# A change to a kernel

A Trainium2 kernel in Tile. Each change is traced through the code before it is run; then its result is given, and at the end why.

## The inputs

From the reference program:

~~~python
D_MODEL = 1024
BATCH = 1
SEQ = 1024
DEPTH = 1
GRID_W = 64
CTX_LEN = 256
D_SSD = D_MODEL
SSD_HEADDIM = 64
SSD_HEADS = D_SSD // SSD_HEADDIM
SSD_GROUPS = 4
SSD_HEADS_PER_GROUP = SSD_HEADS // SSD_GROUPS
SSD_STATE = 128
CONV_W = 5
CHUNK = 128
CONV_DIM = D_SSD + 2 * SSD_GROUPS * SSD_STATE
D_FOURIER = D_MODEL // 2
FOURIER_GROUPS = 4
FOURIER_CH = D_FOURIER // FOURIER_GROUPS
D_MIX = D_SSD + D_FOURIER
D_PROJ = D_SSD + CONV_DIM + 2 * SSD_HEADS + D_FOURIER
N_EXPERT_GROUPS = 4
EXPERTS_PER_GROUP = 8
N_EXPERTS = N_EXPERT_GROUPS * EXPERTS_PER_GROUP
TOP_K_INNER = 2
D_EXPERT = D_MODEL // 2
EXPERT_BLOCK = 128
EPS = 1e-6
kernel_name = 'hybrid_ssd_fourier_hmoe_dit_block'
_drawn_inputs = setup_inputs
def setup_inputs(seed: int = 0) -> dict:
    key = jax.random.key(seed)
    ks = jax.random.split(key, 26)
    f32 = jnp.float32
    def nrm(k, shape, scale):
        return jax.random.normal(k, shape, f32) * scale
    def gain(k, shape):
        return 1.0 + 0.05 * jax.random.normal(k, shape, f32)
    dt0 = jnp.exp(jax.random.uniform(ks[10], (DEPTH, 2, SSD_HEADS), f32,
                                     math.log(1e-3), math.log(1e-1)))
    dt_bias = dt0 + jnp.log(-jnp.expm1(-dt0))
    a_log = jnp.log(jax.random.uniform(ks[11], (DEPTH, 2, SSD_HEADS), f32, 1.0, 16.0))
    return {
        'x': nrm(ks[0], (BATCH, SEQ, D_MODEL), 1.0),
        'c': nrm(ks[1], (BATCH, D_MODEL), 1.0),
        'ctx': nrm(ks[2], (BATCH, CTX_LEN, D_MODEL), 1.0),
        'c_ctx': nrm(ks[3], (D_MODEL,), 1.0),
        'w_mod': nrm(ks[4], (DEPTH, D_MODEL, 6 * D_MODEL), D_MODEL ** -0.5),
        'b_mod': nrm(ks[5], (DEPTH, 6 * D_MODEL), 0.02),
        'norm1': gain(ks[6], (DEPTH, D_MODEL)),
        'w_in': nrm(ks[7], (DEPTH, D_MODEL, D_PROJ), D_MODEL ** -0.5),
        'conv_w': nrm(ks[8], (DEPTH, CONV_W, CONV_DIM), CONV_W ** -0.5),
        'conv_b': nrm(ks[9], (DEPTH, CONV_DIM), 0.02),
        'dt_bias': dt_bias,
        'a_log': a_log,
        'd_skip': gain(ks[12], (DEPTH, SSD_HEADS)),
        'ssd_norm': gain(ks[13], (DEPTH, D_SSD)),
        'w_four': nrm(ks[14], (DEPTH, FOURIER_GROUPS, FOURIER_CH, FOURIER_CH), FOURIER_CH ** -0.5),
        'w_out': nrm(ks[15], (DEPTH, D_MIX, D_MODEL), D_MIX ** -0.5),
        'norm2': gain(ks[16], (DEPTH, D_MODEL)),
        'w_rg': nrm(ks[17], (DEPTH, D_MODEL, N_EXPERT_GROUPS), D_MODEL ** -0.5),
        'b_rg': nrm(ks[18], (DEPTH, N_EXPERT_GROUPS), 0.01),
        'w_re': nrm(ks[19], (DEPTH, N_EXPERT_GROUPS, D_MODEL, EXPERTS_PER_GROUP), D_MODEL ** -0.5),
        'b_re': nrm(ks[20], (DEPTH, N_EXPERT_GROUPS, EXPERTS_PER_GROUP), 0.01),
        'w_eg': nrm(ks[21], (DEPTH, N_EXPERTS, D_MODEL, D_EXPERT), D_MODEL ** -0.5),
        'w_eu': nrm(ks[22], (DEPTH, N_EXPERTS, D_MODEL, D_EXPERT), D_MODEL ** -0.5),
        'w_ed': nrm(ks[23], (DEPTH, N_EXPERTS, D_EXPERT, D_MODEL), D_EXPERT ** -0.5),
        'final_norm': gain(ks[24], (D_MODEL,)),
    }
def setup_inputs(seed=0):
    import zlib
    import numpy as np
    out = dict(_drawn_inputs(seed))
    spreads = {}
    factors = {'d_skip': 5.047, 'b_rg': 3.161, 'b_re': 3.959}
    for name, (base, spread) in spreads.items():
        noise = np.random.default_rng([zlib.crc32(name.encode()), seed]).standard_normal(out[name].shape)
        drawn = base * np.exp(spread * noise) if base else spread * noise
        out[name] = jnp.asarray(drawn.astype(out[name].dtype))
    for name, factor in factors.items():
        out[name] = (out[name] * factor).astype(out[name].dtype)
    return out
~~~

## The kernel

This version passes the check below. Parts that the changes do not touch are left out, as marked.

~~~python
import itertools
from contextlib import ExitStack
import concourse.bass as bass
import concourse.tile as tile
from concourse import mybir
from concourse._compat import with_exitstack
F32 = mybir.dt.float32
F32R = mybir.dt.float32r
I32 = mybir.dt.int32
AF = mybir.ActivationFunctionType
ALU = mybir.AluOpType
AX = mybir.AxisListType
PSUM = bass.MemoryType.PSUM
DRAM = bass.MemoryType.DRAM
P = 128
D = 1024
KT = D // P
L = 1024
LC = 256
NQ = (L + LC) // P
NLAT = L // P
EPS = 1e-6
COL_XS, COL_B, COL_C, COL_DT, COL_F = 1024, 2048, 2560, 3072, 3104
# ... lines 24 to 31 stand in the diff
NRAW = 12
NPRE = (10, 12)
AHEAD = 2
NSPL = 4
# ... lines 36 to 38 left out
def block_kernel(ctx: ExitStack, tc: tile.TileContext, A):
    nc = tc.nc
    V, S, G, T = nc.vector, nc.scalar, nc.gpsimd, nc.tensor
    const = ctx.enter_context(tc.tile_pool(name="const", bufs=1))
    ps = ctx.enter_context(tc.tile_pool(name="ps", bufs=8, space=PSUM))
    dram = ctx.enter_context(tc.tile_pool(name="dram", bufs=1, space=DRAM))
# ... lines 45 to 47 left out
    def row_ap(ap, n, parts=P):
        return bass.AP(tensor=ap.tensor, offset=ap.offset, ap=[[0, parts], [1, n]])
    phase1 = ctx.enter_context(ExitStack())
    wctx = ctx.enter_context(ExitStack())
    stream = wctx.enter_context(tc.tile_pool(name="stream", bufs=2, side="right"))
    begin = ctx.enter_context(ExitStack())
    rows = begin.enter_context(tc.tile_pool(name="rows", bufs=1, side="right"))
    ident0 = rows.tile([P, P], F32, name="ident0")
    nc.scalar.dma_start(ident0, A["k_ident"])
# ... lines 57 to 61 left out
    rows_c = rows.tile([16, P], F32, name="rows_c")
    for i, nm in enumerate(("c", "c_ctx")):
        nc.scalar.dma_start(rows_c[8 * i:8 * i + 8, :],
                            bass.AP(tensor=A[nm].tensor, offset=A[nm].offset, ap=[[P, 8], [1, P]]))
    rows_a = rows.tile([P, P], F32, name="rows_a")
    r = 0
    for nm, n in (("norm1", 8), ("ssd_norm", 8), ("conv_b", 16), ("conv_w", 80), ("b_mod", 16)):
        src = A[nm]
# ... lines 70 to 72 left out
    cols = const.tile([P, 144], F32, name="cols")
# ... lines 74 to 92 left out
    neg_half = const.tile([P, 10], F32, name="neg_half")
    V.memset(neg_half, -0.5)
    ones = const.tile([P, P], F32, name="ones")
    V.memset(ones, 1.0)
    def rsqrt_mean(out, ssq, n, eps, pool):
        t = pool.tile([P, out.shape[1]], F32, name="rs_t", bufs=2)
        V.tensor_scalar(t, ssq, 1.0 / n, eps, op0=ALU.mult, op1=ALU.add)
        G.tensor_tensor(out, t, neg_half[:, : out.shape[1]], op=ALU.pow)
    nc.gpsimd.dma_start(sel4, A["k_sel4"])
    nc.gpsimd.dma_start(tri, A["k_tri"])
    dsk = const.tile([P, 8], F32, name="dsk")
    for j in range(2):
        nc.gpsimd.dma_start(dsk[64 * j:64 * j + 64, :],
                            bass.AP(tensor=A["d_skip"].tensor, offset=A["d_skip"].offset + j, ap=[[0, 64], [2, 8]]))
    x_in = A["x"][0]
    ctx_in = A["ctx"][0]
    w_mod = A["w_mod"][0]
    w_in = A["w_in"][0]
    main = phase1.enter_context(tc.tile_pool(name="main", bufs=1))
    amod = main.tile([P, 2, 8], F32, name="amod")
    bmod = main.tile([P, 2, 8], F32, name="bmod")
    h_hi = main.tile([P, KT, L], F32R, name="h_hi")
    h_lo = main.tile([P, KT, L], F32R, name="h_lo")
    four_d = dram.tile([4, P, L], F32, name="four_d")
    mod_d = dram.tile([4, D], F32, name="mod_d")
    H0_d = dram.tile([P, 4, 2, 256], F32, name="H0_d")
    order = [(c, P) for g in range(4) for c in (COL_XS + g * 256, COL_XS + g * 256 + P, COL_B + g * P)]
    order.append((COL_DT, 32))
# ... lines 121 to 123 left out
    for g in range(4):
        order += [(g * 256 + m * P, P) for m in range(2)]
        if g < 3:
            order += [(c, P) for c in group_cols(g + 1)]
    order += [(COL_F + g * P, P) for g in range(4)]
    ready = []
    nload = [0]
    def load_w():
        if nload[0] == len(order):
            return
        col, n = order[nload[0]]
        nload[0] += 1
        raw = stream.tile([P, KT, P], F32, name="w_raw")
        nc.sync.dma_start(raw[:, :, :n], w_in[:, col:col + n].rearrange("(k p) n -> p k n", p=P))
        hi = stream.tile([P, KT, P], F32R, name="w_hi")
        lo = stream.tile([P, KT, P], F32R, name="w_lo")
        S.activation(hi[:, :, :n], raw[:, :, :n], AF.Copy)
        G.tensor_tensor(lo[:, :, :n], raw[:, :, :n], hi[:, :, :n].bitcast(F32), op=ALU.subtract)
        ready.append((col, hi, lo))
    def next_w(col):
        if not ready:
            load_w()
        c, hi, lo = ready.pop(0)
        assert c == col
# ... lines 148 to 159 left out
    def hb(ap):
        return ap[:, :, None].to_broadcast([P, ap.shape[1], 64])
# ... lines 162 to 188 left out
    MW = 256
    def mod_rows(wp, slices, bufs=2, lag=1):
        def finish(s, acc, bm, n2):
            r, cs = s * MW // D, s * MW % D
            pt = bank((1, MW))
            T.matmul(pt, ones[:, 0:1], acc, start=True, stop=True)
            mr = wp.tile([1, MW], F32, name="mr")
            V.tensor_add(mr, pt, bm)
            if r == 2:
                V.scalar_tensor_tensor(mr, mr, 1.0, n2, op0=ALU.add, op1=ALU.mult)
            stores.append((mod_d[r:r + 1, cs:cs + MW], mr))
        prev, stores = [], []
        for s in slices:
            r, cs = s * MW // D, s * MW % D
# ... lines 203 to 270 left out
        S.activation(dhi, pt, AF.Identity, bias=bmod[:, j, k:k + 1], scale=amod[:, j, k:k + 1])
# ... lines 272 to 279 left out
    def mod_cols(n):
# ... lines 281 to 289 left out
        for i in range(KT):
            c0 = 16 * n + 2 * i
# ... lines 292 to 339 left out
    def latent_h():
        for hf in range(2):
# ... lines 342 to 345 left out
            for k in range(KT):
                if hf == 0 and k == 4:
                    norm_in(6, NQ)
                ts = slice(hf * 512, (hf + 1) * 512)
# ... lines 350 to 378 left out
    def dt_path(dp):
# ... lines 380 to 390 left out
        W = NQ * 32
# ... lines 392 to 400 left out
        S.activation(ex, ex, AF.Exp, scale=-1.0)
# ... lines 402 to 414 left out
        V.scalar_tensor_tensor(acc, acc, 2.0, sr, op0=ALU.add, op1=ALU.mult)
# ... lines 416 to 421 left out
        cs, tot = bank((P, W)), bank((P, W))
# ... lines 423 to 453 left out
    def context_states(cw):
        prev = None
        def finish(g, pss):
            h0 = cw.tile([P, 2, 256], F32, name="h0c")
            for d in range(2):
                V.tensor_mul(hv(h0[:, d, :]), hv(pss[0][:, d * 256:(d + 1) * 256]),
                             hb(dec[:, d, 1 if d == 0 else 0, 4 * g:4 * g + 4]))
                V.tensor_add(h0[:, d, :], h0[:, d, :], pss[1][:, d * 256:(d + 1) * 256])
            nc.sync.dma_start(H0_d[:, g], h0)
# ... lines 463 to 479 left out
    def proj_group(g, st):
# ... lines 481 to 483 left out
        for col, key in zip(group_cols(g), ("x0", "x1", "B", "C")):
# ... lines 485 to 487 left out
            dst = st["xs"][int(key[1])] if key[0] == "x" else st[key]
# ... lines 489 to 587 left out
    def ssd_group(g, st):
# ... lines 589 to 592 left out
        tok = gb.tile([P, NLAT, 384], F32, name="tok")
# ... lines 594 to 665 left out
        def gate(j, m):
# ... lines 667 to 669 left out
            ts = slice(j * 512, (j + 1) * 512)
# ... lines 671 to 676 left out
        last = NLAT - 1
# ... lines 678 to 721 left out
    begin.close()
    cwx.close()
    ga_ctx = ctx.enter_context(ExitStack())
    ga = ga_ctx.enter_context(tc.tile_pool(name="ga", bufs=1, side="right"))
    dtc = ctx.enter_context(ExitStack())
    dp = dtc.enter_context(tc.tile_pool(name="dtp", bufs=1))
    sp = dtc.enter_context(tc.tile_pool(name="csp", bufs=2))
    mdq = dtc.enter_context(tc.tile_pool(name="mdq", bufs=1))
    weave((chain(dt_path(dp), context_rest(), context_states(sp)), 38.0), (proj_group(0, sts[0]), 4 * TILE_W),
          (mod_rows(mdq, range(4, 12), 6, 2), 18.0))
    dtc.close()
    cstage.close()
    gb = ssd_ctx.enter_context(tc.tile_pool(name="gb", bufs=1))
    wk = ssd_ctx.enter_context(tc.tile_pool(name="wk", bufs=2))
    for g in range(4):
        nxt, w = [proj_z(g, sts[g])], 2
        if g < 3:
            nxt.append(proj_group(g + 1, sts[g + 1]))
# ... lines 740 to 744 left out
    ssd_ctx.close()
    phase1.close()
    late = ctx.enter_context(tc.tile_pool(name="late", bufs=1))
    g2row = late.tile([P, D], F32, name="g2row")
    NTAB = NE + NFIX + NX
# ... lines 750 to 755 stand in the diff
    iot = late.tile([P, NE], F32, name="iot")
# ... lines 757 to 763 stand in the diff
    gates = late.tile([P, NLAT, 2], F32, name="gates")
    base = late.tile([P, NLAT + 1, NE], F32, name="base")
    moe_ctx = ctx.enter_context(ExitStack())
    raw_pool = moe_ctx.enter_context(tc.tile_pool(name="raw", bufs=1))
    places_free = list(range(NRAW))
    def new_raw(shape, dt=F32):
        n = places_free.pop(0)
        return n, raw_pool.tile(shape, dt, name="e_raw", tag=f"e_raw{n}")
    phase2 = ctx.enter_context(ExitStack())
# ... lines 773 to 780 stand in the diff
    def load_wo(j, pool, tag, bufs, eng):
        n, k2 = j // 6, j % 6 * 2
        wo_raw[j] = pool.tile([P, 2, 512], F32, name="wo_raw", tag=tag, bufs=bufs)
        eng.dma_start(wo_raw[j], A["w_out"][0, k2 * P:(k2 + 2) * P, n * 512:(n + 1) * 512]
                      .rearrange("(k p) n -> p k n", p=P))
    def split_wo(j):
        w, raw = wo[j], wo_raw[j]
        if j % 6 < 4:
            for i in range(2):
                sn = sn_cols[:, j % 6 * 2 + i:j % 6 * 2 + i + 1]
                S.activation(w[:, 0, i], raw[:, i], AF.Copy, scale=sn)
                V.scalar_tensor_tensor(w[:, 1, i], raw[:, i], sn, w[:, 0, i].bitcast(F32), op0=ALU.mult,
                                       op1=ALU.subtract)
        else:
            S.activation(w[:, 0], raw, AF.Copy)
            V.tensor_tensor(w[:, 1], raw, w[:, 0].bitcast(F32), op=ALU.subtract)
    def tokens(g):
        edge, pab = specs.pop(g)
        ft = fo.tile([P, L], F32, name="ft", bufs=2)
# ... lines 800 to 832 left out
        G.tensor_tensor(mlo, mx, mhi.bitcast(F32), op=ALU.subtract)
# ... lines 834 to 836 left out
    def prep_rs(c):
        pr = bank((P, 1))
        T.matmul(pr, reds.pop(c), ones[:, 0:1], start=True, stop=True)
        rss[c] = opl.tile([P, 1], F32, name="rs")
        rsqrt_mean(rss[c], pr, D, 4 * EPS, opl)
# ... lines 842 to 868 left out
                load_ga(3 + i)
            yield 0.1
    weave((four_back(), 24.0), (prep_first(), 1.3))
# ... lines 872 to 877 stand in the diff
    nc.sync.dma_start(wr[:, :, 0:4], A["w_rg"][0].rearrange("(k p) g -> p k g", p=P))
    for g in range(4):
        nc.sync.dma_start(wr[:, :, 4 + 8 * g:12 + 8 * g], A["w_re"][0, g].rearrange("(k p) e -> p k e", p=P))
    br = op.tile([P, 36], F32, name="br")
    nc.sync.dma_start(br[:, 0:4], row_ap(A["b_rg"], 4))
    nc.sync.dma_start(br[:, 4:36], row_ap(A["b_re"], 32))
    mrows = op.tile([16, P], F32, name="mrows")
    nc.sync.dma_start(mrows, mod_d[1:3, :].rearrange("r (k p) -> (r k) p", p=P))
    def prep_four(c):
        split_mix(four_d, c, 4, ow)
        x1s[c] = ow.tile([P, D], F32, name="x1", bufs=3)
        return nc.sync.dma_start(x1s[c], x_in[c * P:(c + 1) * P, :])
    last_load = prep_four(0)
    for i in range(3, 6):
        load_wo(WO_ORDER[6 + i], ow, ("x1T", "x1T", "x1")[i - 3], (2, 2, 3)[i - 3], nc.sync)
# ... lines 893 to 896 left out
    for j, nm in ((0, "g1row"), (2, "a2row"), (1, "s2row")):
        row[j] = op.tile([P, D], F32, name=nm)
        with tc.issue_after(last_load.ins):
            nc.sync.dma_start(row[j], mod_d[j:j + 1, :].to_broadcast([P, D]))
# ... lines 901 to 903 left out
    def router_weights():
# ... lines 905 to 907 left out
        V.tensor_tensor(wra, wr, mcol[:, 8:16, None].to_broadcast([P, KT, 36]), op=ALU.mult)
        pt = bank((P, 36))
        for k in range(KT):
            T.matmul(pt, mcol[:, k:k + 1].to_broadcast([P, P]), wr[:, k, :], start=(k == 0), stop=(k == KT - 1))
        V.tensor_add(br, br, pt)
# ... lines 913 to 922 stand in the diff
    MT = 0.65
    def product(units):
        for c, n, part in units:
            if (c, 8) in mh:
                parts[c] = mh.pop((c, 8)) + mh.pop((c, 4))
                sq2s[c] = ow.tile([P, 2], F32, name="sq2", bufs=3)
            ks = range(8, 12) if part else range(0, 8)
            pt = acc[n, part] = bank()
            if (c, n, part) == (NLAT - 1, 1, 1):
                t = ow.tile([P, 512], F32, name="mixt")
                V.tensor_scalar_mul(t, acc[n, 0], rss[c])
                mix_in(c, slice(n * 512, (n + 1) * 512), t)
# ... lines 935 to 940 left out
            if part:
                cs = slice(n * 512, (n + 1) * 512)
                t = ow.tile([P, 512], F32, name="mixt")
                if (c, n, part) == (NLAT - 1, 1, 1):
                    for i in range(2):
                        ci = slice(n * 512 + i * 256, n * 512 + (i + 1) * 256)
# ... lines 947 to 949 left out
                else:
                    S.activation(t, acc[n, 0], AF.Copy, scale=rss[c])
                    V.tensor_add(t, t, pt)
                    mix_in(c, cs, t)
                S.activation(t, x1s[c][:, cs], AF.Square, accum_out=sq2s[c][:, n:n + 1])
    def second_norm(c):
        ts = slice(c * P, (c + 1) * P)
        x1, sq2 = x1s[c], sq2s[c]
# ... lines 958 to 960 left out
    def second_mod(c):
        ts = slice(c * P, (c + 1) * P)
        x1, sq2 = x1s[c], sq2s[c]
# ... lines 964 to 970 left out
    def turn(c, halves=(0, 1)):
        if 0 in halves:
            x1Ts[c] = ow.tile([P, KT, P], F32, name="x1T")
# ... lines 974 to 980 left out
    def router(c, halves=(0, 1)):
# ... lines 982 to 989 left out
        if c % 2 == 0:
            lgs[c // 2] = ow.tile([P, 2, 36], F32, name="lg")
        lg = lgs[c // 2]
        V.scalar_tensor_tensor(lg[:, c % 2], pt, sq2s[c][:, 1:2], br, op0=ALU.mult, op1=ALU.add)
    def rt(n, name):
        return ow.tile([P, 2, n], F32, name=name, bufs=1)
    def bc(ap, n):
        return ap.to_broadcast([P, 2, n])
    def io(n):
        return iot[:, None, 0:n].to_broadcast([P, 2, n])
    def first_max(vals, n, name):
        m = rt(1, name + "_m")
        V.tensor_reduce(m, vals, axis=AX.X, op=ALU.max)
        t = rt(n, name + "_t")
        V.tensor_tensor(t, vals, bc(m, n), op=ALU.is_lt)
        V.scalar_tensor_tensor(t, t, 64.0, io(n), op0=ALU.mult, op1=ALU.add)
# ... lines 1006 to 1011 stand in the diff
        lgg = lg[:, :, 0:4]
        mg, ig = first_max(lgg, 4, "fg")
        eg = rt(4, "eg")
# ... lines 1015 to 1017 left out
        V.tensor_reduce(pg, eg, axis=AX.X, op=ALU.add)
        V.reciprocal(pg, pg)
        og = rt(4, "og")
        V.tensor_tensor(og, io(4), bc(ig, 4), op=ALU.is_equal)
        sl4 = ow.tile([P, 2, 4, 8], F32, name="sl4", bufs=1)
        V.tensor_tensor(sl4, lg[:, :, 4:36].rearrange("p c (g e) -> p c g e", g=4),
                        og[:, :, :, None].to_broadcast([P, 2, 4, 8]), op=ALU.mult)
        sl = rt(8, "sl")
        V.tensor_reduce(sl, sl4.rearrange("p c g e -> p c e g"), axis=AX.X, op=ALU.add)
# ... lines 1027 to 1030 left out
        V.tensor_tensor(o1, io(8), bc(i1, 8), op=ALU.is_equal)
# ... lines 1032 to 1036 left out
        V.tensor_tensor(o2, io(8), bc(i2, 8), op=ALU.is_equal)
        zs = rt(1, "zs")
        V.tensor_reduce(zs, es, axis=AX.X, op=ALU.add)
        V.reciprocal(zs, zs)
        V.tensor_tensor(es, es, bc(zs, 8), op=ALU.mult)
        pj = rt(2, "pj")
        st8 = rt(8, "st8")
        for j, o in enumerate((o1, o2)):
            V.tensor_tensor(st8, es, o, op=ALU.mult)
            V.tensor_reduce(pj[:, :, j:j + 1], st8, axis=AX.X, op=ALU.add)
        ps2 = rt(1, "ps2")
        V.tensor_reduce(ps2, pj, axis=AX.X, op=ALU.add)
        V.reciprocal(ps2, ps2)
        V.tensor_tensor(ps2, ps2, pg, op=ALU.mult)
        V.tensor_tensor(gates[:, c0:c0 + 2, :], pj, bc(ps2, 2), op=ALU.mult)
# ... lines 1052 to 1054 left out
        ohr = oh[:, c0:c0 + 2]
# ... lines 1056 to 1060 left out
    def places(r):
        c0 = 2 * r
        ohr = oh[:, c0:c0 + 2]
        bothf = boths.pop(r).rearrange("p c e -> p (c e)")
# ... lines 1065 to 1067 left out
        for i in range(2):
            V.tensor_add(base[:, c0 + i + 1, :], base[:, c0 + i, :], pp[:, (2 + i) * NE:(3 + i) * NE])
        pos = rt(NE, "pos")
        V.tensor_add(pos, base[:, c0:c0 + 2, :], pp[:, 0:2 * NE].rearrange("p (c e) -> p c e", e=NE))
        pm = ow.tile([P, 2, 2, NE], F32, name="pm", bufs=1)
# ... lines 1073 to 1079 stand in the diff
        ohs = ow.tile([P, 2, 2, P], F32, name="ohs", bufs=1)
        for i in range(2):
            for j in range(2):
                V.tensor_scalar(ohs[:, i, j], iotp, posj[:, c0 + i, j:j + 1], None, op0=ALU.is_equal)
        slotp[r] = ohs, rv
    def tables_of(r):
        ohs, rv = slotp.pop(r)
# ... lines 1087 to 1095 left out
    w_g, w_u, w_d = A["w_eg"][0], A["w_eu"][0], A["w_ed"][0]
    def load_part(e, i):
        w = (w_g, w_u, w_d)[i // 2]
        w = w[e] if isinstance(e, int) else w[bass.ds(e, 1)].rearrange("o k n -> (o k) n")
        place, raw = new_raw([P, 4, 512])
        if i < 4:
            load = nc.sync.dma_start(raw, w.rearrange("(p k) n -> p k n", p=P)[:, i % 2 * 4:i % 2 * 4 + 4, :])
        else:
            load = nc.sync.dma_start(raw.rearrange("p (k j) n -> p k (j n)", j=2),
                                     w[i % 2 * 2 * P:(i % 2 + 1) * 2 * P, :].rearrange("(k p) n -> p k n", p=P))
        loads.append(load.ins)
        if len(loads) > AHEAD:
            tc.add_manual_dep(load.ins, loads[-1 - AHEAD].name,
                              mybir.DependencyInfo(mybir.DependencyClass.Sync, mybir.DependencyReason.DATA),
# ... lines 1110 to 1121 stand in the diff
        b, f, f2 = group
        return [(b, 0), (f, 0), (f, 1), (b, 1), (f2, 0), (f2, 1), (b, 2), (f, 2), (f2, 2)]
    seq = [(st, 2 * u + i) for g in groups for st, u in units_of(g) for i in range(2)]
    weights, regs = {}, {}
    def load_ahead(upto=NE, n=None):
        for j in range(len(weights), n or len(seq)):
            st, i = seq[j]
            if st >= upto or not places_free:
                break
            if st >= K0 and st not in regs:
                col = steps[st][0]
                regs[st] = nc.values_load(perm[0:1, col:col + 1], engines=[mybir.EngineType.SP], min_val=0,
                                          max_val=NE - 1)
            weights[st, i] = load_part(regs.get(st, st), i)
# ... lines 1136 to 1141 stand in the diff
    mid_c = [[(c, n, part) for n in range(2) for part in range(2)] for c in range(1, N1)]
    last_c = [(c, n, part) for n in range(2) for c in (N1, N1 + 1) for part in range(2)]
    def end_tile(c):
        second_norm(c)
        if c < NLAT - 1:
            second_mod(c)
        if c + 2 < NLAT:
# ... lines 1149 to 1151 left out
    def at(t, f, *args):
        tasks.append((t, f, args))
# ... lines 1154 to 1176 left out
    for i, dt in enumerate(itertools.chain(*(product(u) for u in (first_c, *mid_c, last_c)))):
        now += dt
        if i % 4 == 3:
            next(g2gen, None)
        while tasks and tasks[0][0] <= now + 0.01:
            _, f, args = tasks.pop(0)
            f(*args)
    second_norm(NLAT - 1)
# ... lines 1185 to 1188 left out
    nc.sync.dma_start(g2row, mod_d[3:4, :].to_broadcast([P, D]))
    load_ahead(K0, NPRE[0])
    turn(NLAT - 1, [1])
    router(NLAT - 1, [1])
    route(3)
    second_mod(NLAT - 1)
    load_ahead(K0, NPRE[1])
# ... lines 1196 to 1201 stand in the diff
    def tmp(shape, name, dt=F32):
        return mp.tile(shape, dt, name=name, bufs=1)
    def sums(row, name):
        t = tmp([P, 2, NE], name)
        V.tensor_copy(t[:, 0], row)
        for i, d in enumerate((1, 2, 4, 8, 16)):
            a, b = t[:, i % 2], t[:, (i + 1) % 2]
            V.tensor_copy(b[:, 0:d], a[:, 0:d])
            V.tensor_add(b[:, d:], a[:, d:], a[:, 0:NE - d])
        return t[:, 1]
# ... lines 1212 to 1224 stand in the diff
        V.scalar_tensor_tensor(key, base[0:NE, NLAT, :], float(NE), iot[0:NE], op0=ALU.mult, op1=ALU.subtract)
        V.tensor_scalar(key[:, 0:K0], iot[0:NE, 0:K0], -1.0, -float(NE), op0=ALU.mult, op1=ALU.add)
        kc, rc = tmp([NE, 1], "rk_kc"), tmp([NE, 1], "rk_rc")
        V.tensor_mul(t, key, eye)
        V.tensor_reduce(kc, t, axis=AX.X, op=ALU.add)
        V.tensor_scalar(t, key, kc, None, op0=ALU.is_gt)
        V.tensor_reduce(rc, t, axis=AX.X, op=ALU.add)
# ... lines 1232 to 1238 stand in the diff
        tt = tmp([NE, 2 * P], "rk_tt")
        V.tensor_copy(tt, pt)
        pp = bank((P, 3 * NE))
        T.matmul(pp[0:1, 2 * NE:], pc, pm, start=True, stop=True)
        for i in range(2):
            T.matmul(pp[:, i * NE:(i + 1) * NE], tt[:, i * P:(i + 1) * P], pm, start=True, stop=True)
# ... lines 1245 to 1250 stand in the diff
        for v, g in itertools.groupby([2 * P] * NFIX + ROWS[NFIX:]):
            m = len(list(g))
            V.memset(cap[:, r:r + m], float(v))
# ... lines 1254 to 1256 left out
        V.tensor_reduce(cc, cap, axis=AX.X, op=ALU.add)
        return rc, cc
    def more_tables(rc, cc):
        t = tmp
        NO = NFIX + NX
        pr = bank((P, 2 * NE))
        for i, c in enumerate((rc, cc)):
            T.matmul(pr[:, i * NE:(i + 1) * NE], c.to_broadcast([NE, P]), ident[0:NE, 0:NE], start=True, stop=True)
# ... lines 1265 to 1267 left out
        ovi = t([P, NE], "ovi", I32)
        V.tensor_sub(ov, base[:, NLAT, :], rk[:, 1])
        V.tensor_scalar_add(ovi, ov, 127.0)
        V.tensor_scalar(ovi, ovi, 7, None, op0=ALU.arith_shift_right)
        V.tensor_copy(ov, ovi)
        V.tensor_scalar_max(ov, ov, 0.0)
        inc = sums(ov, "rk_c2")
# ... lines 1275 to 1281 stand in the diff
        V.tensor_reduce(oc, cmp, axis=AX.X, op=ALU.add)
        yield
        po = bank((1, NX))
        T.matmul(po, oc, ident[0:NX, 0:NX], start=True, stop=True)
        oef = t([1, NX + 1], "oef")
        V.tensor_copy(oef[:, 0:NX], po)
        V.tensor_copy(oef[:, NX:], inc[0:1, NE - 1:NE])
        V.tensor_copy(noe, oef)
        yield
        N2 = NLAT * 2
# ... lines 1292 to 1294 left out
        for i, row in enumerate((rk[:, 0], rk[:, 1], ob)):
            x = t([P, N2], f"ovx{i}")
            V.tensor_tensor(om, ohn, row[:, None, :].to_broadcast([P, N2, NE]), op=ALU.mult)
            V.tensor_reduce(x[:, :, None], om, axis=AX.X, op=ALU.add)
            xs3.append(x)
            yield
        xr, xc, xo = xs3
        V.tensor_sub(xc, posj.rearrange("p c j -> p (c j)"), xc)
        bi, bf = t([P, N2], "ovbi", I32), t([P, N2], "ovbf")
        V.tensor_copy(bi, xc)
        V.tensor_scalar(bi, bi, 7, None, op0=ALU.arith_shift_right)
        V.tensor_copy(bf, bi)
        slot = t([P, N2], "ovsl")
        V.scalar_tensor_tensor(slot, bf, -128.0, xc, op0=ALU.mult, op1=ALU.add)
        xq, g2 = t([P, N2], "ovxq"), t([P, N2], "ovg2")
        V.scalar_tensor_tensor(xq, xo, NFIX + 1.0, bf, op0=ALU.add, op1=ALU.add)
        V.scalar_tensor_tensor(xq, bf, 0.0, xq, op0=ALU.is_ge, op1=ALU.mult)
        V.tensor_scalar(g2, xr, float(NFIX), None, op0=ALU.is_lt)
        V.scalar_tensor_tensor(g2, bf, -1.0, g2, op0=ALU.is_equal, op1=ALU.mult)
# ... lines 1314 to 1321 stand in the diff
        for m in range(0, N2, 4):
            px = bank((P, 2 * NO))
            for n in range(m, m + 4):
                ohx = mp.tile([P, NO], F32, name="ohx")
                V.tensor_scalar(ohx, iot[:, 0:NO], xq[:, n:n + 1], None, op0=ALU.is_equal)
                ohs = mp.tile([P, P], F32, name="ohs")
                V.tensor_scalar(ohs, iotp, slot[:, n:n + 1], None, op0=ALU.is_equal)
                rv = mp.tile([P, 2, NO], F32, name="rv")
                V.tensor_scalar_mul(rv[:, 0], ohx, tv[:, n:n + 1])
                V.tensor_scalar_mul(rv[:, 1], ohx, gf[:, n:n + 1])
                T.matmul(px, ohs, rv.rearrange("p a b -> p (a b)"), start=(n == m), stop=(n == m + 3))
            if m:
                V.tensor_add(acc, acc, px)
            else:
# ... lines 1336 to 1341 stand in the diff
        lo = mp.tile([P, 2, 512], F32R, name="e_lo", bufs=NSPL)
        w = raw[:, k:k + 2, :]
        S.activation(hi, w, AF.Copy)
        V.tensor_tensor(lo, w, hi.bitcast(F32), op=ALU.subtract)
        return hi, lo
    def kind_of(cols):
        return "three" if len(cols) > 1 else "two" if rows_of(cols[0]) in TWO else "one"
    def turned(src, kind, name, kt):
        n = src.shape[0]
        def new(part, m, dt):
            t = mp.tile([P, kt, P], dt, name=name + part, tag=name, bufs=XBUFS[name])
            return t.rearrange("p k t -> p (k t)")[:, 0:kt * m].rearrange("p (k t) -> p k t", t=m)
        whole = None
        if kind == "one":
            whole = new("w", n, F32)
        elif kind == "two":
# ... lines 1358 to 1361 left out
        for j in range(0, kt, 4):
            pt = bank((P, 4 * n))
            for i in range(4):
                T.transpose(pt[:, i * n:(i + 1) * n], src[:, (j + i) * P:(j + i + 1) * P], ident[:n, :n])
            pt = pt.rearrange("p (k t) -> p k t", t=n)
            if kind == "one":
# ... lines 1368 to 1371 left out
        return (whole,) if kind == "one" else (hi, lo, whole)
    def mm(out, kind, x, k, w, i, first, last):
        if kind == "one":
# ... lines 1375 to 1377 left out
        if kind == "three":
            T.matmul(out, xh[:, k, :], w[0][:, i, :], start=first, stop=False)
            T.matmul(out, xh[:, k, :], w[1][:, i, :], start=False, stop=False)
            T.matmul(out, xl[:, k, :], w[0][:, i, :], start=False, stop=last)
            return
        low = lambda: T.matmul(out[0:xh.shape[2]], xh[:, k, :], w[1][:, i, :], start=False, stop=False)
        if last:
            low()
        T.matmul(out, both[:, k, :], w[0][:, i, :], start=first, stop=last)
        if not last:
            low()
    def rows_bank(kind, x):
        return bank(((x[2] if kind == "two" else x[0]).shape[2], 512))
# ... lines 1391 to 1397 left out
    def half_up(kind, xs, st, i0, mid):
        pts = [rows_bank(kind, x) for x in xs]
        for k2 in range(0, KT, 2):
            part = i0 + k2 // 4
            raw = weights[st, part][1]
            w = raw[:, k2 % 4:k2 % 4 + 2, :] if kind == "one" else split(raw, k2 % 4)
            for x, pt in zip(xs, pts):
                for i in range(2):
                    mm(pt, kind, x, k2 + i, w, i, k2 + i == 0, k2 + i == KT - 1)
            if k2 % 4:
                done(st, part)
            if k2 == 4:
                mid()
        return pts
    def down(kind, cols, as_, st, mid):
        ys = [mp.tile([P, D], F32, name="e_y", bufs=2)[:rows_of(col)] for col in cols]
        pts = [[rows_bank(kind, a) for a in as_] for _ in range(2)]
        for k in range(4):
            raw = weights[st, 4 + k // 2][1]
            w = raw[:, k % 2 * 2:k % 2 * 2 + 2, :] if kind == "one" else split(raw, k % 2 * 2)
            for n in range(2):
                for a, pt in zip(as_, pts[n]):
                    mm(pt, kind, a, k, w, n, k == 0, k == 3)
            if k % 2:
                done(st, 4 + k // 2)
            if k == 1:
                mid()
        for n in range(2):
            ns = slice(n * 512, (n + 1) * 512)
            for col, y, pt in zip(cols, ys, pts[n]):
                m = rows_of(col)
# ... lines 1429 to 1437 stand in the diff
        return t
    def up_prod(t, pu):
        n = t.shape[0]
        a = mp.tile([P, 512], F32, name="e_a", tag="e_t", bufs=5)[:n]
        V.tensor_mul(a, t, folded(pu, a))
        return a
    class Expert:
        def __init__(self, st, cols):
            self.st, self.cols, self.kind = st, cols, kind_of(cols)
        def fetch(self):
            self.rows = [gather(c) for c in self.cols]
        def turn_x(self):
            self.xs = [turned(x, self.kind, "xe", KT) for x in self.rows]
        def turn_a(self):
            self.ats = [turned(a, self.kind, "ae", 4) for a in self.as_]
        def unit(self, u, mid):
            if u == 0:
                pg = half_up(self.kind, self.xs, self.st, 0, mid)
                self.ts = [up_gate(p, rows_of(c)) for p, c in zip(pg, self.cols)]
            elif u == 1:
# ... lines 1458 to 1468 stand in the diff
        regs[e] = nc.values_load(first[:, e:e + 1], engines=[mybir.EngineType.SP], min_val=0, max_val=NE - 1)
    load_ahead(K0)
    tables = more_tables(*rank_experts())
# ... lines 1472 to 1477 stand in the diff
            for _ in tables:
                pass
        for st in then:
            experts[st].fetch()
        units = units_of(group)
# ... lines 1483 to 1501 stand in the diff
            more_expert = Expert(NE + j, [col])
            more_expert.fetch()
            more_expert.turn_x()
            for u in range(3):
# ... lines 1506 to 1528 stand in the diff
    t = {}
    t["k_ident"] = np.eye(P, dtype=np.float32)
    le = (i[:, None] <= i[None, :])
    t["k_tri"] = np.stack([le, le.T], 1).astype(np.float32)
    t["k_sel4"] = np.tile(np.eye(2, dtype=np.float32), (2, 1))
    t["k_mask"] = (np.stack([~le, ~le.T], 1) * np.float32(-1e30)).astype(np.float32)
    n = np.arange(P)
    ang = 2 * np.pi * (n[:, None] * n[None, :] % P) / P
    t["k_dft"] = (np.stack([np.cos(ang), np.sin(ang)], 1) / np.sqrt(L * P)).astype(np.float32)
    n = np.arange(256)
    tab = np.zeros((4, 2, P, 256))
    for q, (f, odd) in enumerate(((np.cos, 0), (np.cos, 1), (np.sin, 0), (np.sin, 1))):
        tab[q] = f((2 * np.pi / L) * (n[:, None] * (2 * n[None, :] + odd) % L)).reshape(2, P, 256)
    t["k_tab"] = np.ascontiguousarray(tab.transpose(2, 0, 1, 3)).astype(np.float32)
    t["k_alt"] = np.where(n % 2 == 0, 1.0, -1.0).astype(np.float32)[None]
# ... lines 1544 to 1552 stand in the diff
        "d_skip", "ssd_norm", "w_four", "w_out", "norm2", "w_rg", "b_rg", "w_re", "b_re", "w_eg", "w_eu", "w_ed",
        "final_norm"]
def kernel(**inputs):
    import numpy as np
    import concourse.bacc as bacc
    from concourse.bass_utils import run_bass_kernel_spmd
    nc = bacc.Bacc("TRN2", target_bir_lowering=False, num_devices=1)
    arrays = {n: np.ascontiguousarray(inputs[n]) for n in _INS}
    arrays.update(_tables())
    A = {}
    feed = {}
    for n, a in arrays.items():
        feed[f"in_{n}"] = a
        A[n] = nc.dram_tensor(f"in_{n}", a.shape, mybir.dt.from_np(a.dtype), kind="ExternalInput").ap()
    A["out"] = nc.dram_tensor("out_0", (1, L, D), F32, kind="ExternalOutput").ap()
    with tile.TileContext(nc) as tc:
        block_kernel(tc, A)
    r = run_bass_kernel_spmd(nc, [feed], core_ids=[0])
    return r.results[0]["out_0"]
~~~

## The check

Each version is built for the chip and then run in the instruction-level simulator with its race detector on. The run must end, and the outputs must be finite and agree with the reference within bounds. A version can fail by a data race, a semaphore race, a deadlock, NaN or inf, wrong values, a read of memory that it has not written, or a refusal by the build. The simulator fills memory that was never written with NaN and refuses most reads of bytes that still belong to an earlier tile. Tile gives a tile its slot at its first write; tiles of one tag take their slots in the order in which the code first writes them, while other ready work may be reordered; a deadlock over slots is found when the kernel is built. The race detector takes semaphore waits and drains, with what follows from them, as order. Queue order serves between TensorE's matmuls and transposes, except in the row-tile case below; on another engine it does not order a compute instruction's write after an earlier compute instruction's read, whatever the distance. It also counts as data races, when nothing orders them, two engines on one PSUM bank and 32-partition quadrant, reads included; two matmuls from different row tiles of one tiling mode into one bank and quadrant; and two Pool instructions in which different Q7 cores both read or both write the same 16 partitions, the cores being counted from each operand's start partition. A wait on an engine's compute instruction covers its earlier compute instructions. Most reads of SBUF or PSUM bytes last written under another tensor's name are refused, padding included.

## Change 1, to the kernel above

~~~diff
--- before.py
+++ after.py
@@ -24,8 +24,9 @@
 NE = 32
 K0 = 2
 NFIX = 3
-BIG = (3, 4, 5, 0, 6, 7, 1, 8, 9, 2, 10, 11)
-FEW = (2, 1, 2, 1, 2, 1, 1, 2, 1, 1, 2, 2)
+BIG = (3, 4, 5, 0, 6, 7, 1, 8, 9, 2, 10)
+FEW = (2, 1, 2, 1, 2, 2, 1, 2, 1, 2, 2)
+LAST = 11
 ROWS = [128] * 8 + [96] * 4 + [64] * 12 + [32] * 6 + [128] * K0
 TWO = (64, 32)
 NX = 20
@@ -750,6 +751,7 @@
     gate_t = late.tile([P, NTAB], F32, name="gate_t")
     tabs = late.tile([P, 2 * NE], F32, name="tabs")
     idx_t = late.tile([P, NTAB], I32, name="idx_t")
+    idx_x = late.tile([P, NTAB], I32, name="idx_x")
     perm = late.tile([1, NE], I32, name="perm")
     first = late.tile([1, K0], I32, name="first")
     noe = late.tile([1, NX + 1], I32, name="noe")
@@ -757,7 +759,7 @@
     nc.scalar.dma_start(iot, A["k_iota"])
     iotp = late.tile([P, P], F32, name="iotp")
     nc.scalar.dma_start(iotp, A["k_iotp"])
-    sid = late.tile([P, 2, NLAT + 1], F32, name="sid")
+    sid = late.tile([P, 2, 2 * NLAT], F32, name="sid")
     nc.scalar.dma_start(sid, A["k_tok"])
     oh = late.tile([P, NLAT, 2, NE], F32, name="oh")
     posj = late.tile([P, NLAT, 2], F32, name="posj")
@@ -773,8 +775,9 @@
     opl = phase2.enter_context(tc.tile_pool(name="opl", bufs=2))
     fo_ctx = ctx.enter_context(ExitStack())
     fo = fo_ctx.enter_context(tc.tile_pool(name="fo", bufs=1, side="right"))
-    xb = dram.tile([L + P, D], F32, name="xb")
-    hb2 = dram.tile([L + P, D], F32, name="hb2")
+    xb = dram.tile([L, D], F32, name="xb")
+    hb2 = dram.tile([L, D], F32, name="hb2")
+    yb = dram.tile([2 * L, D], F32, name="yb")
     wo = [new_raw([P, 2, 2, 512], F32R)[1] for _ in range(NRAW)]
     places_free.extend(range(NRAW))
     wo_raw = {}
@@ -872,6 +875,8 @@
     fo_ctx.close()
     ga_ctx.close()
     wctx.close()
+    xgp = moe_ctx.enter_context(tc.tile_pool(name="xgp", bufs=1, side="right"))
+    xgs = [xgp.tile([P, D], F32, name=f"xg{i}") for i in range(2)]
     op = phase2.enter_context(tc.tile_pool(name="op", bufs=1, side="right"))
     ow = phase2.enter_context(tc.tile_pool(name="ow", bufs=2, side="right"))
     wr = op.tile([P, KT, 36], F32, name="wr")
@@ -913,10 +918,8 @@
     strict = op.tile([P, P], F32, name="strict")
     V.tensor_sub(strict, tri[:, 0, :], ident)
     V.memset(base[:, 0, :], 0.0)
-    zero = ow.tile([P, D], F32, name="zero", tag="x1T")
-    G.memset(zero, 0.0)
-    nc.scalar.dma_start(xb[L:L + P, :], zero)
-    nc.scalar.dma_start(hb2[L:L + P, :], zero)
+    for t in xgs:
+        G.memset(t, 0.0)
     def mix_in(c, cs, t):
         V.tensor_mul(t, t, g1row[:, cs])
         V.tensor_add(x1s[c][:, cs], x1s[c][:, cs], t)
@@ -1006,6 +1009,8 @@
         ix = rt(1, name + "_i")
         V.tensor_reduce(ix, t, axis=AX.X, op=ALU.min)
         return m, ix
+    def token_rows(cs):
+        V.tensor_scalar(idx_x[:, cs], idx_t[:, cs], 4 * L - 1 - L, None, op0=ALU.bitwise_and)
     def route(r):
         c0 = 2 * r
         lg = lgs.pop(r)
@@ -1073,7 +1078,7 @@
         V.tensor_tensor(pm, ohr, pos[:, :, None, :].to_broadcast([P, 2, 2, NE]), op=ALU.mult)
         V.tensor_reduce(posj[:, c0:c0 + 2, :], pm, axis=AX.X, op=ALU.add)
         tv = rt(2, "tv")
-        V.tensor_tensor(tv, sid[:, 0, c0:c0 + 2, None].to_broadcast([P, 2, 2]), posj[:, c0:c0 + 2, :], op=ALU.subtract)
+        V.tensor_tensor(tv, sid[:, 0, 2 * c0:2 * c0 + 4].rearrange("p (c j) -> p c j", j=2), posj[:, c0:c0 + 2, :], op=ALU.subtract)
         rv = ow.tile([P, 2, 2, 2, NE], F32, name="rv", bufs=1)
         V.tensor_tensor(rv[:, :, :, 1], ohr, gates[:, c0:c0 + 2, :, None].to_broadcast([P, 2, 2, NE]), op=ALU.mult)
         V.tensor_tensor(rv[:, :, :, 0], ohr, tv[:, :, :, None].to_broadcast([P, 2, 2, NE]), op=ALU.mult)
@@ -1110,12 +1115,18 @@
                               reason="loads in flight")
         return place, raw
     steps = [[NE - K0 + e] for e in range(K0)]
+    steps_last = NE - 1
     groups = [list(range(K0))]
-    few = iter(range(len(BIG), NE - K0))
+    few = iter(range(LAST + 1, NE - K0))
     for r, m in zip(BIG, FEW):
         groups.append(list(range(len(steps), len(steps) + 1 + m)))
         steps += [[r, NE + r] if r < NFIX else [r]] + [[next(few)] for _ in range(m)]
+    groups.append([len(steps)])
+    steps.append([LAST])
+    assert len(steps) == NE
     def units_of(group):
+        if len(group) == 1:
+            return [(group[0], u) for u in range(3)]
         if len(group) == 2:
             b, f = group
             return [(b, 0), (f, 0), (b, 1), (f, 1), (b, 2), (f, 2)]
@@ -1136,6 +1147,8 @@
     def done(st, i):
         places_free.append(weights[st, i][0])
         load_ahead()
+        if len(weights) == len(seq):
+            load_fins()
     CW = 24 * MT
     N1 = NLAT - 2
     first_c = [(0, n, part) for part in range(2) for n in range(2)]
@@ -1196,6 +1209,7 @@
     places(3)
     tables_of(3)
     V.tensor_scalar(idx_t[:, NE - K0:NE], tabs[:, 0:K0], sid[:, 1, 0:1], None, op0=ALU.add)
+    token_rows(slice(NE - K0, NE))
     V.tensor_copy(gate_t[:, NE - K0:NE], tabs[:, NE:NE + K0])
     phase2.close()
     mp = moe_ctx.enter_context(tc.tile_pool(name="moe", bufs=2))
@@ -1212,13 +1226,15 @@
     def rows_of(col):
         return ROWS[col] if col < NE else P
     last_gather = [None]
-    def gather(col):
-        n = rows_of(col)
-        xg = mp.tile([P, D], F32, name="xg", bufs=3)
-        i = G.indirect_dma_start(out=xg[:n], out_offset=None, in_=hb2,
-                                 in_offset=bass.IndirectOffsetOnAxis(ap=idx_t[:n, col:col + 1], axis=0))
+    taken = itertools.count()
+    def rows_at(src, idx, n, last=L - 1):
+        xg = xgs[next(taken) % len(xgs)]
+        i = G.indirect_dma_start(out=xg[:n], out_offset=None, in_=src, bounds_check=last, oob_is_err=False,
+                                 in_offset=bass.IndirectOffsetOnAxis(ap=idx[:n], axis=0))
         last_gather[0] = i.ins
         return xg[:n]
+    def gather(col):
+        return rows_at(hb2, idx_x[:, col:col + 1], rows_of(col))
     def rank_experts():
         eye = ident[0:NE, 0:NE]
         key, t = tmp([NE, NE], "rk_k"), tmp([NE, NE], "rk_t")
@@ -1232,7 +1248,7 @@
         pm = tmp([NE, NE], "rk_p")
         V.tensor_scalar(pm, iot[0:NE], rc, None, op0=ALU.is_equal)
         pc = tmp([NE, 1], "rk_pc")
-        V.tensor_scalar_add(pc, sid[0:NE, 1, 0:1], -float(L))
+        V.tensor_scalar_add(pc, sid[0:NE, 1, 0:1], -2.0 * L)
         pt = bank((NE, 2 * P))
         for i in range(2):
             T.transpose(pt[:, i * P:(i + 1) * P], tabs[:, i * NE:(i + 1) * NE], ident)
@@ -1245,6 +1261,7 @@
         n = NE - K0
         V.tensor_copy(perm, pp[0:1, 2 * NE:])
         V.tensor_scalar(idx_t[:, 0:n], pp[:, 0:n], sid[:, 1, 0:1], None, op0=ALU.add)
+        token_rows(slice(0, n))
         V.tensor_copy(gate_t[:, 0:n], pp[:, NE:NE + n])
         cap = tmp([NE, NE], "rk_cap")
         r = 0
@@ -1275,7 +1292,7 @@
         ob = t([P, NE], "ob")
         V.tensor_sub(ob, inc, ov)
         cmp, oc, pj = t([NX, NE], "cmp"), t([NX, 1], "oc"), t([NX, 1], "opj")
-        V.tensor_scalar_add(pj, sid[0:NX, 1, 0:1], -float(L))
+        V.tensor_scalar_add(pj, sid[0:NX, 1, 0:1], -2.0 * L)
         V.tensor_scalar(cmp, ob[0:NX], pj, None, op0=ALU.is_le)
         V.scalar_tensor_tensor(cmp, inc[0:NX], pj, cmp, op0=ALU.is_gt, op1=ALU.mult)
         V.tensor_mul(cmp, cmp, iot[0:NX])
@@ -1314,8 +1331,7 @@
         V.scalar_tensor_tensor(g2, xr, 1.0, g2, op0=ALU.add, op1=ALU.mult)
         V.scalar_tensor_tensor(xq, xq, -1.0, g2, op0=ALU.add, op1=ALU.add)
         tv = t([P, N2], "ovtv")
-        V.tensor_tensor(tv.rearrange("p (c j) -> p c j", j=2), sid[:, 0, 0:NLAT, None].to_broadcast([P, NLAT, 2]),
-                        slot.rearrange("p (c j) -> p c j", j=2), op=ALU.subtract)
+        V.tensor_sub(tv, sid[:, 0], slot)
         yield
         gf = gates.rearrange("p c j -> p (c j)")
         acc = t([P, 2 * NO], "ovacc")
@@ -1336,6 +1352,7 @@
                 V.tensor_copy(acc, px)
             yield
         V.tensor_scalar(idx_t[:, NE:], acc[:, 0:NO], sid[:, 1, 0:1], None, op0=ALU.add)
+        token_rows(slice(NE, NTAB))
         V.tensor_copy(gate_t[:, NE:], acc[:, NO:])
     def split(raw, k):
         hi = mp.tile([P, 2, 512], F32R, name="e_hi", bufs=NSPL)
@@ -1429,9 +1446,12 @@
                 V.scalar_tensor_tensor(y[:, ns], folded(pt, y[:, ns]), gate_t[:m, col:col + 1], g2row[:m, ns],
                                        op0=ALU.mult, op1=ALU.mult)
         return list(zip(cols, ys))
-    def add_rows(col, y):
-        G.indirect_dma_start(out=xb, out_offset=bass.IndirectOffsetOnAxis(ap=idx_t[:rows_of(col), col:col + 1], axis=0),
-                             in_=y, in_offset=None, compute_op=ALU.add)
+    def put_rows(dst, idx, col, y, last):
+        return G.indirect_dma_start(
+            out=dst, out_offset=bass.IndirectOffsetOnAxis(ap=idx[:rows_of(col), col:col + 1], axis=0), in_=y,
+            in_offset=None, bounds_check=last, oob_is_err=False)
+    def keep_rows(col, y):
+        put_rows(yb, idx_t, col, y, 2 * L - 1)
     def up_gate(pg, n):
         t = mp.tile([P, 512], F32, name="e_t", bufs=5)[:n]
         S.activation(t, folded(pg, t), AF.Silu)
@@ -1458,11 +1478,15 @@
                 pu = half_up(self.kind, self.xs, self.st, 2, mid)
                 self.as_ = [up_prod(t, p) for t, p in zip(self.ts, pu)]
             else:
-                for col, y in down(self.kind, self.cols, self.ats, self.st, mid):
-                    add_rows(col, y)
+                self.ys = down(self.kind, self.cols, self.ats, self.st, mid)
+                if self.st != steps_last:
+                    for col, y in self.ys:
+                        keep_rows(col, y)
     experts = [Expert(st, cols) for st, cols in enumerate(steps)]
     for st in groups[0]:
         experts[st].fetch()
+    xgs.append(mp.tile([P, D], F32, name="xg", bufs=1))
+    V.memset(xgs[-1], 0.0)
     for e in range(K0):
         with tc.issue_after(last_gather[0]):
             G.memset(first[:, e:e + 1], e)
@@ -1472,6 +1496,57 @@
     load_ahead()
     for st in groups[0]:
         experts[st].turn_x()
+    out = A["out"][0]
+    fin_x, fin_y, stores = {}, {}, []
+    fn = []
+    def norm_rows(src, n):
+        o = mp.tile([P, D], F32, name="fin_o", tag="e_hi", bufs=NSPL)[:n]
+        sq2 = mp.tile([P, 2], F32, name="fsq")
+        S.activation(o, src, AF.Square, accum_out=sq2[:n, 0:1])
+        t = mp.tile([P, 1], F32, name="fin_t")[:n]
+        V.tensor_scalar(t, sq2[:n, 0:1], 1.0 / D, EPS, op0=ALU.mult, op1=ALU.add)
+        G.tensor_tensor(sq2[:n, 1:2], t, neg_half[:n, 0:1], op=ALU.pow)
+        V.scalar_tensor_tensor(o, src, sq2[:n, 1:2], fn[0][:n], op0=ALU.mult, op1=ALU.mult)
+        return o
+    def load_fin(c):
+        place, raw = new_raw([P, 2, D])
+        if c < NLAT:
+            nc.sync.dma_start(raw, xb[c * P:(c + 2) * P].rearrange("(c p) n -> p c n", p=P))
+            fin_x[c], fin_x[c + 1] = raw[:, 0], raw[:, 1]
+        else:
+            nc.sync.dma_start(raw, yb.rearrange("(j t) n -> t j n", j=2)[(c - NLAT) * P:(c - NLAT + 1) * P])
+            fin_y[c - NLAT] = raw, place
+    def load_fins():
+        if not fn:
+            fn.append(mp.tile([P, D], F32, name="fn", tag="e_lo", bufs=NSPL))
+            nc.sync.dma_start(fn[0], row_ap(A["final_norm"], D))
+        while places_free and fin_todo and (fin_todo[0] < NLAT or not todo_first):
+            load_fin(fin_todo.pop(0))
+    todo_first = [True]
+    fin_todo = [*range(0, NLAT, 2), *range(NLAT, 2 * NLAT)]
+    def fin(c):
+        y, place = fin_y.pop(c)
+        x = fin_x.pop(c)
+        V.tensor_add(x, x, y[:, 0])
+        V.tensor_add(x, x, y[:, 1])
+        places_free.append(place)
+        load_fins()
+        stores.append(nc.scalar.dma_start(out[c * P:(c + 1) * P, :], norm_rows(x, P)))
+    def other_rows(col):
+        n = rows_of(col)
+        V.tensor_scalar(idx_o, idx_t[:, col:col + 1], L, None, op0=ALU.bitwise_xor)
+        x = rows_at(xb, idx_x[:, col:col + 1], n)
+        V.tensor_add(x, x, rows_at(yb, idx_o, n, 2 * L - 1))
+        return x
+    def finish(col, y, s):
+        V.tensor_add(s, s, y)
+        put = put_rows(out, idx_x, col, norm_rows(s, rows_of(col)), L - 1)
+        for st in stores:
+            tc.add_manual_dep(put.ins, st.ins.name,
+                              mybir.DependencyInfo(mybir.DependencyClass.Sync, mybir.DependencyReason.DATA),
+                              reason="rows written before")
+        stores[:] = [put]
+    idx_o = late.tile([P, 1], I32, name="idx_o")
     for n, group in enumerate(groups):
         then = groups[n + 1] if n + 1 < len(groups) else []
         if any(len(steps[st]) > 1 for st in then):
@@ -1483,19 +1558,35 @@
         at_mid = {}
         for st in group:
             u = units.index((st, 1)) + 1
-            at_mid.setdefault(u, []).append(experts[st].turn_a)
+            if then:
+                at_mid.setdefault(u, []).append(experts[st].turn_a)
         for i, st in enumerate(then):
             at_mid.setdefault(max(len(units) - len(group) + i - 1, 0), []).append(experts[st].turn_x)
         for i, (st, u) in enumerate(units):
             def mid():
                 for f in at_mid.get(i, []):
                     f()
+                if not then:
+                    for c in ((0,), (3, 4), (5, 6))[u]:
+                        fin(c)
+            if not then and u == 2:
+                experts[st].turn_a()
             experts[st].unit(u, mid)
             if n or i > 2:
                 next(tables, None)
-    n_more = nc.values_load(noe[0:1, NX:NX + 1], min_val=0, max_val=NX)
+            if not then and u == 0:
+                fin(1)
+                fin(2)
+                s = other_rows(LAST)
+        if len(then) == 1:
+            todo_first.clear()
+            load_fins()
+            n_more = nc.values_load(noe[0:1, NX:NX + 1], min_val=0, max_val=NX)
+    fin(7)
     def more(j):
         with tc.If(n_more > j):
+            if j == 0:
+                keep_rows(*experts[-1].ys[0])
             e = nc.values_load(noe[0:1, j:j + 1], min_val=0, max_val=NE - 1)
             col = NE + NFIX + j
             weights.update({(NE + j, i): load_part(e, i) for i in range(6)})
@@ -1506,23 +1597,11 @@
                 if u == 2:
                     more_expert.turn_a()
                 more_expert.unit(u, lambda: None)
+            finish(*more_expert.ys[0], other_rows(col))
             if j + 1 < NX:
                 more(j + 1)
+    finish(*experts[-1].ys[0], s)
     more(0)
-    moe_ctx.close()
-    fp = ctx.enter_context(tc.tile_pool(name="fin", bufs=NLAT))
-    fn = fp.tile([P, D], F32, name="fn", bufs=1)
-    nc.scalar.dma_start(fn, row_ap(A["final_norm"], D))
-    for c in range(NLAT):
-        ts = slice(c * P, (c + 1) * P)
-        xo = fp.tile([P, D], F32, name="xo")
-        nc.sync.dma_start(xo, xb[ts, :])
-        o = fp.tile([P, D], F32, name="o")
-        sq2 = fp.tile([P, 2], F32, name="fsq")
-        S.activation(o, xo, AF.Square, accum_out=sq2[:, 0:1])
-        rsqrt_mean(sq2[:, 1:2], sq2[:, 0:1], D, EPS, fp)
-        V.scalar_tensor_tensor(o, xo, sq2[:, 1:2], fn, op0=ALU.mult, op1=ALU.mult)
-        nc.scalar.dma_start(A["out"][0, ts, :], o)
 def _tables():
     import numpy as np
     i = np.arange(P)
@@ -1544,9 +1623,9 @@
     t["k_iota"] = np.tile(np.arange(NE, dtype=np.float32), (P, 1))
     t["k_iotp"] = np.tile(np.arange(P, dtype=np.float32), (P, 1))
     p = np.arange(P, dtype=np.float32)[:, None]
-    tok = np.zeros((P, 2, NLAT + 1), np.float32)
-    tok[:, 0, :NLAT] = np.arange(NLAT) * P + p - L
-    tok[:, 1] = L + p
+    tok = np.zeros((P, 2, 2 * NLAT), np.float32)
+    tok[:, 0] = np.arange(2 * NLAT) // 2 * P + p + np.arange(2 * NLAT) % 2 * L - 2 * L
+    tok[:, 1] = 2 * L + p
     t["k_tok"] = tok
     return t
 _INS = ["x", "c", "ctx", "c_ctx", "w_mod", "b_mod", "norm1", "w_in", "conv_w", "conv_b", "dt_bias", "a_log",
~~~

### Trace

1. The hunks in order.
 - Constants: `BIG` 11 entries, new `FEW`, `LAST = 11`.
 - `late`: new `idx_x`, `sid` widened to [P,2,16].
 - DRAM: `xb`/`hb2` lose their padding block, new `yb` [2L,D].
 - `xgp` on the right with two lasting tiles `xgs`; their memsets replace the zero stores.
 - `token_rows`; `tv` carries the choice j.
 - `steps`/`groups`: a closing group of one; `units_of`; `done` calls `load_fins`.
 - `gather` becomes bounds-checked `rows_at`, taking `xgs` in turn instead of the pool tag `xg` with `bufs=3`.
 - `-2.0 * L` in two places; `tv` in `more_tables`.
 - `add_rows` becomes `put_rows`/`keep_rows`; `Expert.unit` keeps `ys`.
 - A third `xgs` tile from `mp`, memset.
 - The finishing code (`norm_rows`, `load_fin`, `fin`, `other_rows`, `finish`), the loop, `more`, and removal of the old tail; `k_tok`.

2. Step count. `FEW` sums 2+1+2+1+2+2+1+2+1+2+2 = 18, and `range(12, 30)` holds 18. Steps: 2 + 11 + 18 + 1 = 32, so `assert len(steps) == NE` holds, `next(few)` never runs dry, and `LAST` is step 31 = `steps_last`.

3. Index arithmetic. `tok[:, 0]` gives t + j·1024 − 2048; a filled slot p holds that minus p, and adding `sid[:, 1, 0:1]` = 2048 + p gives t + 1024·j, within 0..2047. An empty slot gives 2048 + p. The mask 4096−1−1024 = 3071 clears bit 10: filled slots give t, empty ones stay at 2048 and up, beyond `L - 1`. XOR with 1024 maps t to t + 1024 and back, and empties to 3072 + p, beyond `2 * L - 1`. The Trainium skill's page on scalar operands says bit-vector immediates are raw bits, so int32 in and out are exact. In `more_tables`, `tv` and `slot` are both [P,16]. These close.

4. Does a skipped gather row read unwritten bytes? `for t in xgs: G.memset(t, 0.0)` covers the first two and `V.memset(xgs[-1], 0.0)` the third. Skipped rows hold zeros or an older finite row, and their results are dropped by the same bounds. Closed.

5. Buffer turns. `rows_at` takes `xgs[next(taken) % len(xgs)]`. The first two fetches use numbers 0 and 1 with length 2; afterwards the length is 3. These are lasting tiles: a fourth fetch does not wait for a slot as a pool tile would; it is simply a later write to the same tile in program order.
 Gathers per group:
 - group 1 (r=3, m=2): 3, numbers 2–4
 - group 2 (r=4, m=1): 2, numbers 5–6
 - group 3 (r=5, m=2): 3, numbers 7–9
 - group 4 (r=0, m=1): step [0, 32] plus one, 3, numbers 10–12
 - groups 5, 6 (r=6, 7): 3 each, 13–18
 - group 7 (r=1, m=1): 3, numbers 19–21
 - group 8 (r=8, m=2): 3, numbers 22–24
 - group 9 (r=9, m=1): 2, numbers 25–26
 - group 10 (r=2, m=2): step [2, 34] plus two, 4, numbers 27–30.

6. Question: is number 27 read before 30 overwrites it? In the loop, `for st in then: experts[st].fetch()` runs for the whole next group before `units = units_of(group)`. The reads, `turn_x`, are put in `at_mid` and called later. So all four gathers precede every `turn_x` of that group. 27 % 3 = 0 and 30 % 3 = 0, so `xgs[0]` first receives table column 2, then the second few column.
 That column: the earlier groups used 2+1+2+1+2+2+1+2+1 = 14 few entries, so group 10 gets 26 and 27; number 30 is column 27, `ROWS[27]` = 32. Rows 0..31 of `xgs[0]` filled in column 27 are replaced by those tokens before `turned(x, self.kind, "xe", KT)` reads them for step [2, 34].

7. Does the damage reach the output? Rank 2 is among the fullest experts and its column 2 has 128 slots, so slots 0..31 hold real tokens. With 2048 choices over 32 experts (mean 64), rank 27 still normally holds tokens. Those rows go through the rank-2 expert, are multiplied by `gate_t` of column 2, and are put by `keep_rows` at column 2's `idx_t` rows. The numbers are finite and belong to other tokens. `folded` and the split only affect how the products are formed; nothing re-reads `hb2` for column 2. The old `FEW` had 1 at r=2, so three buffers sufficed there. This is a wrong-value fault, ordered and free of a race.

8. `yb` before the finish. `if self.st != steps_last` omits step 31's rows, and overflow rows come only in `more`. So `fin` loads `yb` rows nobody has written, NaN under the fill. Do they stay in the result? `tensor_add` and `norm_rows` work row by row, so only those tokens' `out` rows are affected. `finish(*experts[-1].ys[0], s)` rewrites LAST's tokens; `more` stores LAST's row at j = 0 and rewrites overflow tokens from `other_rows`, and with two overflow choices the later pass has both. The final output is thus repaired, but NaN exists on the way, and this is a second danger: a checker that stops on it would end the run earlier.

9. Order of the rewrites to `out`. `fin` stores collect in `stores`; `put` gets a Sync edge from each, then `stores[:] = [put]` chains the next. The Trainium skill's DMA page says only the completion semaphore orders DMAs, and these edges supply that. Duplicate destinations within one put do not arise for real slots: an expert sees a token once.

10. Places and shapes. `new_raw([P, 2, D])` is 8 KiB per partition, like [P,4,512]. `load_fins` defers the `yb` loads until `todo_first.clear()`, after the keeps of group 10 are traced; before that, of `fin_todo`, only the four `xb` loads go. Twelve places hold the six parts of step 31 and these loads. `fin_o` shares tag `e_hi` at 4 KiB, as [P,2,512]. No blocking cycle is visible. `idx_o` is written before each use. The full space total cannot be formed from the printed lines.

11. Weighing. The overwrite of `xgs[0]` follows from the constants on every schedule and puts wrong tokens' rows into rank 2's products. The `yb` NaN rows are transient and rewritten, so they rank as a possible earlier stop. The forecast is a run that ends with finite outputs that differ from the reference.

Verdict before the run: it gives wrong values (chance of passing: 5 in 100).

### Result

The version deadlocked.

~~~text
DeadlockException: Deadlock detected!
Tile e_y_12829 (needed by I-12757, BassTileConditionalBlock from kernel.py::1587) is waiting for a slot of tag 'e_y' (without tag= or offset=, a tile's tag is its name) of pool 'moe' (bufs=2); only 1 of that tag's slots is held (by e_y_12593), but this control-flow block can't start until as many are free as its body uses.
If the tiles on a line above must be live at the same time, raise bufs= for their tag or give some of them another tag.
  line 1647, in kernel: with tile.TileContext(nc) as tc:
~~~

## Trying a fix

The message says the conditional `with tc.If(n_more > j):` cannot start: its body needs both free slots of tag `e_y` (bufs=2), and `e_y_12593` holds one. `down` allocates `e_y`. The line `keep_rows(*experts[-1].ys[0])`, which the change put inside the block, uses step 31's `y` there, so that tile cannot be released before the block, while the nested bodies allocate further `e_y` tiles. A repair must finish every use of the outer tile first. Storing it before `more(0)` needs no extra SBUF; a separate tag would need 4 KiB. Two hidden dangers are mended too. As step 6 found, four gathers share three `xgs` buffers; `FEW` gives rank 2 one companion instead. Step 8's unwritten `yb` rows get zeros.

~~~diff
--- before.py
+++ after.py
@@ -26,5 +26,5 @@
 NFIX = 3
 BIG = (3, 4, 5, 0, 6, 7, 1, 8, 9, 2, 10)
-FEW = (2, 1, 2, 1, 2, 2, 1, 2, 1, 2, 2)
+FEW = (2, 1, 2, 1, 2, 2, 1, 2, 2, 1, 2)
 LAST = 11
 ROWS = [128] * 8 + [96] * 4 + [64] * 12 + [32] * 6 + [128] * K0
@@ -921,4 +921,6 @@
     for t in xgs:
         G.memset(t, 0.0)
+    for c in range(2 * NLAT):
+        nc.scalar.dma_start(yb[c * P:(c + 1) * P, :], xgs[c % 2])
     def mix_in(c, cs, t):
         V.tensor_mul(t, t, g1row[:, cs])
@@ -1586,6 +1588,4 @@
     def more(j):
         with tc.If(n_more > j):
-            if j == 0:
-                keep_rows(*experts[-1].ys[0])
             e = nc.values_load(noe[0:1, j:j + 1], min_val=0, max_val=NE - 1)
             col = NE + NFIX + j
@@ -1601,4 +1601,5 @@
             if j + 1 < NX:
                 more(j + 1)
+    keep_rows(*experts[-1].ys[0])
     finish(*experts[-1].ys[0], s)
     more(0)
~~~

Both uses of step 31's `y` now precede the conditional, so both `e_y` slots can be free when it starts. `FEW` still sums to 18, and no group gathers more than three times. The zero stores precede every `keep_rows`, and Tile orders the later rewrites of `xgs` after them. SBUF demand is unchanged. The remaining risk is another tile held across the block: `fn` holds an `e_lo` slot, but overflow experts of kind "one" split nothing. A pass is likely. Chance of passing: 72 in 100.

The patched version passed the check.

The pass confirms the `e_y` cure: step 31's tile is done with before `more(0)`. It does not prove the `FEW` and zeroing hunks, never run alone, nor was the patched version run on a chip. Given up is the store on overflow only; it now always runs, beside sixteen zero stores. "A repair must finish every use of the outer tile first" is too strict: as the message says, another tag would also do, here for step 31's tile, where SBUF has room.

## Why change 1 failed

The rule that decides the case comes from the message: this control-flow block can't start until as many slots of tag `e_y` are free as its body uses. Here step 31's tile, written outside the block and read inside it, keeps its slot, while the nested blocks use further `e_y` tiles and wait for both slots of the tag. Before change 1, `add_rows` consumed each result at once, so none was live across the block.

On a chip. The build stops while the instructions are being ordered, so no program exists and nothing reaches a chip.

The trace in hindsight. Step 10 went wrong: "No blocking cycle is visible". It counted the raw places and never the `e_y` slots. It also misnumbered a group: `todo_first.clear()` comes after group 11 (r=10), not group 10. Step 8 had even quoted that "`more` stores LAST's row at j = 0", but only for its data, not as a reader that keeps a tile live into the `If`. The printed `bufs=2` of `e_y`, the call of `more_expert.unit` inside the block and the new `keep_rows` there would have shown it.

The overwrite of steps 5 to 7 does recount: group 10 makes four gathers over three tiles. The patched version removes it through `FEW`, and no printed run shows what it would have done. The leap of steps 7 and 11 from wrong rows to a failure of the bounds stayed unsupported, since the size of the error was never estimated. The ranking was wrong in any case: a build refusal precedes any value.

Step 8's unwritten `yb` rows were a real read of unwritten memory in the printed code (not run). The patched version zeroes all 16 blocks of `yb` first. Steps 8 and 11 were wrong to rank that read as only a possible earlier stop, since the check lists a read of unwritten memory as a failure in itself. Step 4's "older finite row" does not hold beside it either: with overflow, `other_rows` can gather such `yb` rows into the same `xgs` tiles whose skipped rows a later gather keeps.

To carry over. When a change keeps a pool tile alive so that a conditional block reads it, and the body uses further tiles of that tag, nested blocks included, check that tag's slots: while the kept tile holds one, a nested block may never find as many free as its body uses. The 20 tiles of this body share two slots.
